# A change to a kernel

A Trainium2 kernel in Tile. Each change is traced through the code before it is run; then its result is given, and at the end why.

## The inputs

From the reference program:

~~~python
D_MODEL = 1024
BATCH = 1
SEQ = 256
DEPTH = 2
DEC_BATCH = 8
DEC_SEQ = 1
PAST_LEN = 1024
PAGE_SIZE = 128
F32 = jnp.float32
RET_HEADS = 4
RET_DK = 128
RET_DV = 128
RET_CHUNK = 128
ROPE_BASE = 10000.0
SSD_HEADS = 16
SSD_HEAD_DIM = 64
SSD_GROUPS = 2
SSD_STATE = 128
SSD_CONV = 4
SSD_CHUNK = 128
SSD_INNER = SSD_HEADS * SSD_HEAD_DIM
SSD_CONV_DIM = SSD_INNER + 2 * SSD_GROUPS * SSD_STATE
SWA_Q_HEADS = 8
SWA_KV_HEADS = 2
SWA_HEAD_DIM = 64
WINDOW = 128
SWA_QBLK = 128
N_BUCKETS = 32
BUCKET_MAX_DIST = 128
D_FF = ((8 * D_MODEL // 3 + 255) // 256) * 256
ALPHA = (2 * DEPTH) ** 0.25
BETA = (8 * DEPTH) ** -0.25
EPS = 1e-5
IN_SIZES = (RET_HEADS * RET_DK, RET_HEADS * RET_DK, RET_HEADS * RET_DV, RET_HEADS * RET_DV,
            SSD_INNER, SSD_CONV_DIM, SSD_HEADS,
            SWA_Q_HEADS * SWA_HEAD_DIM, SWA_KV_HEADS * SWA_HEAD_DIM, SWA_KV_HEADS * SWA_HEAD_DIM,
            3 * D_MODEL)
N_IN = sum(IN_SIZES)
~~~

The reference program's inputs, by name, type and shape:

~~~text
x_prompt: float32 [1, 256, 1024]
x_sample: float32 [8, 1, 1024]
state_ret: float32 [2, 8, 4, 128, 128]
state_ssm: float32 [2, 8, 16, 64, 128]
state_conv: float32 [2, 8, 3, 1536]
cache_swa_k: float32 [2, 8, 128, 2, 64]
cache_swa_v: float32 [2, 8, 128, 2, 64]
w_in: float32 [2, 1024, 8464]
conv_w: float32 [2, 4, 1536]
conv_b: float32 [2, 1536]
dt_bias: float32 [2, 16]
a_log: float32 [2, 16]
d_skip: float32 [2, 16]
ssd_norm_w: float32 [2, 1024]
sinks: float32 [2, 8]
rel_bias: float32 [32, 8]
w_br_ret: float32 [2, 512, 1024]
w_br_ssd: float32 [2, 1024, 1024]
w_br_swa: float32 [2, 512, 1024]
w_out: float32 [2, 1024, 1024]
ln1_g: float32 [2, 1024]
ln1_b: float32 [2, 1024]
ln2_g: float32 [2, 1024]
ln2_b: float32 [2, 1024]
w_ffn_gate: float32 [2, 1024, 2816]
w_ffn_up: float32 [2, 1024, 2816]
w_ffn_down: float32 [2, 2816, 1024]
~~~

## The kernel

This version passes the check below. Parts that the changes do not touch are left out, as marked.

~~~python
import math
from contextlib import ExitStack, nullcontext
import numpy as np
import concourse.bass as bass
import concourse.tile as tile
from concourse import mybir
from concourse._compat import with_exitstack
F32 = mybir.dt.float32
F32R = mybir.dt.float32r
AF = mybir.ActivationFunctionType
ALU = mybir.AluOpType
AX = mybir.AxisListType
PSUM = bass.MemoryType.PSUM
DRAM = bass.MemoryType.DRAM
D = 1024
DEPTH = 2
SEQ = 256
NS = 8
T = SEQ + NS
KB = D // 128
N_IN = 8464
D_FF = 2816
KF = D_FF // 128
ALPHA = (2 * DEPTH) ** 0.25
EPS = 1e-5
PAST = 1024
NEG = -1e30
RSCALE = 128**-0.5
CONV = 1536
QR, KR, VR, GR, ZZ, XBC, DT, QC, KC, GATE = 0, 512, 1024, 1536, 2048, 3072, 4608, 4624, 5136, 5392
def _bucket(dist):
    n, mx = 32, 128
    e = n // 2
    df = np.maximum(dist, 1).astype(np.float32)
    large = e + (np.log(df / np.float32(e)) / np.float32(math.log(mx / e)) * np.float32(n - e)).astype(np.int32)
    return np.where(dist < e, dist, np.minimum(large, n - 1))
# ... lines 37 to 42 left out
    half = 64
# ... lines 44 to 53 left out
    lg = np.log(1.0 - 2.0 ** (-5.0 - np.arange(4)))
# ... lines 55 to 83 left out
    off, cols, at = {}, [], 0
# ... lines 85 to 91 left out
_CST, _OFF = _constants()
LOG_GAMMA = [math.log(1.0 - 2.0 ** (-5.0 - h)) for h in range(4)]
class Kern:
    def __init__(self, ctx, tc, a):
        self.ctx, self.tc, self.nc, self.a = ctx, tc, tc.nc, a
        self.last, self.after = {}, ()
        E = ctx.enter_context
        self.cp = E(tc.tile_pool(name="cp", bufs=1))
        self.xp = E(tc.tile_pool(name="xp", bufs=1))
        self.wp = E(tc.tile_pool(name="wp", bufs=4))
        self.wps, self.nstrip = [self.wp], 0
        self.hp = E(tc.tile_pool(name="hp", bufs=3))
        self.gp = E(tc.tile_pool(name="gp", bufs=4))
        self.psg = E(tc.tile_pool(name="psg", bufs=4, space=PSUM))
        self.psm = E(tc.tile_pool(name="psm", bufs=4, space=PSUM))
        self.dp = E(tc.tile_pool(name="dp", bufs=2, space=DRAM))
    def mm(self, out, lhsT, rhs, start=True, stop=True):
        return self.nc.tensor.matmul(out, lhsT, rhs, start=start, stop=stop).ins
    def tr(self, out, in_):
        k = in_.shape[0]
        self.nc.tensor.transpose(out, in_, self.c("ident")[:k, :k])
    def c(self, name):
        at, n = _OFF[name]
        return self.cst[:, at : at + n]
    def act(self, out, in_, func=AF.Copy, bias=None, scale=1.0, accum=None):
        kw = {}
        if bias is not None:
            kw["bias"] = bias
        if accum is not None:
            kw["accum_out"] = accum
        i = self.nc.scalar.activation(out=out, in_=in_, func=func, scale=scale, **kw)
        self.last[func] = i.ins
        return i.ins
    def tt(self, out, a, b, op):
        return self.nc.vector.tensor_tensor(out=out, in0=a, in1=b, op=op).ins
    def mul(self, out, a, b):
        self.tt(out, a, b, ALU.mult)
    def add(self, out, a, b):
        self.tt(out, a, b, ALU.add)
    def sub(self, out, a, b):
        self.tt(out, a, b, ALU.subtract)
    def stt(self, out, a, s, b, op0, op1):
        return self.nc.vector.scalar_tensor_tensor(out=out, in0=a, scalar=s, in1=b, op0=op0, op1=op1).ins
    def ts(self, out, a, s1, op0, s2=None, op1=None):
        kw = {"op1": op1} if op1 is not None else {}
        self.nc.vector.tensor_scalar(out=out, in0=a, scalar1=s1, scalar2=s2, op0=op0, **kw)
    def dma(self, out, in_):
        return self.nc.gpsimd.dma_start(out, in_).ins
    def ld(self, out, in_):
        self.nc.sync.dma_start(out, in_)
    def pm(self, name):
        return self.psm.tile([128, 512], F32, tag="m", name=name)
    def pg(self, name):
        return self.psg.tile([128, 512], F32, tag="g", name=name)
    def strip(self, pieces, shape, name):
        pool = self.wps[self.nstrip % len(self.wps)]
        self.nstrip += 1
        t = pool.tile([128, 2048], F32, tag="w", bufs=4 if pool is self.wp else 2, name=name)
# ... lines 150 to 154 left out
        for lo, hi, ap in pieces:
# ... lines 156 to 161 left out
    def wsplit(self, raw, shape):
        n = int(np.prod(shape))
        h = self.hp.tile([128, 1024], F32R, tag="wh", name="wh")
        l = self.hp.tile([128, 1024], F32R, tag="wl", name="wl")
        spec = {2: "p (a b) -> p a b", 3: "p (a b c) -> p a b c"}[len(shape)]
        kw = dict(zip("abc", shape))
        kw.pop("abc"[len(shape) - 1])
        hv, lv = h[:, :n].rearrange(spec, **kw), l[:, :n].rearrange(spec, **kw)
        hf = h[:, :n].bitcast(F32).rearrange(spec, **kw)
        self.act(hv, raw)
        self.sub(lv, raw, hf)
        if len(shape) == 3:
            hv = h[:, :n].rearrange("p (a b) -> p a b", a=shape[0])
            lv = l[:, :n].rearrange("p (a b) -> p a b", a=shape[0])
        return hv, lv
    def mm3(self, ps, wh, wl, xh, xl, first, last):
        self.mm(ps, wh, xh, first, False)
        self.mm(ps, wh, xl, False, False)
        self.mm(ps, wl, xh, False, last)
    def xsplit(self, h, l, src):
        self.act(h, src)
        self.sub(l, src, h.bitcast(F32))
    def gemm(self, w, x, ps, first=True, last=True):
        wh, wl = w
        n = len(x)
        for k in range(n):
            self.mm3(ps, wh[:, k], wl[:, k], x[k][0], x[k][1], first and k == 0, last and k == n - 1)
    def gemm_kouter(self, ws, x, pss):
        n = len(x)
        for k in range(n):
            for (wh, wl), ps in zip(ws, pss):
                self.mm3(ps, wh[:, k], wl[:, k], x[k][0], x[k][1], k == 0, k == n - 1)
    def load_x(self):
        nc, a, cp = self.nc, self.a, self.cp
        keep = _OFF["flip"][0]
        self.cst = cp.tile([128, keep], F32, name="cst")
        nc.sync.dma_start(self.cst[:, 0:128], a["cst"][:, 0:128])
        self.xb = [self.xp.tile([128, KB, T + 2], F32R, name=f"x{c}") for c in "hl"]
# ... lines 200 to 203 left out
        nc.sync.dma_start(xt[0], a["x_prompt"][0, 0:128])
        nc.sync.dma_start(xt[1], a["x_prompt"][0, 128:256])
        nc.sync.dma_start(xs, a["x_sample"][:, 0])
        for k in range(KB):
            ps = self.pm("ps_x")
            for c in range(2):
                self.tr(ps[:, c * 128 : (c + 1) * 128], xt[c][:, k * 128 : (k + 1) * 128])
            self.tr(ps[:, SEQ:T], xs[:, k * 128 : (k + 1) * 128])
            self.xsplit(*self.x[k], ps[:, :T])
        self.eps = cp.tile([128, 2], F32, name="eps")
        self.neg = cp.tile([128, 128], F32R, name="neg")
# ... lines 215 to 217 left out
    def load_const(self):
        nc, a = self.nc, self.a
        keep = _OFF["flip"][0]
        nc.sync.dma_start(self.cst[:, 128:], a["cst"][:, 128:keep])
        self.cs0 = self.T2("cs0")[:, : _CST.shape[1] - keep]
        nc.sync.dma_start(self.cs0, a["cst"][:, keep:])
        self.par = [None] * DEPTH
    def params(self, l):
        nc, a, cp = self.nc, self.a, self.cp
        rows = self.T2("par_rows")[:100, :128]
        q = nc.sync.dma_start
        q(rows[0:48], a["conv_w"][l].rearrange("t (b c) -> (t b) c", c=128))
        q(rows[48:60], a["conv_b"][l].rearrange("(b c) -> b c", c=128))
        for n, nm in enumerate(("ln1_g", "ln1_b", "ln2_g", "ln2_b", "ssd_norm_w")):
            q(rows[60 + 8 * n : 68 + 8 * n], a[nm][l].rearrange("(b c) -> b c", c=128))
        ps = self.pm("ps_par")
        self.tr(ps[:, :100], rows)
        t = cp.tile([128, 100], F32, name=f"par{l}")
        self.act(t[:, :60], ps[:, :60], scale=0.5)
        self.act(t[:, 60:], ps[:, 60:100])
        hd = cp.tile([128, 16 + 16 + 8 + 8], F32, name=f"head{l}")
        q(hd[:, 0:16], a["dt_bias"][l].partition_broadcast(128))
        q(hd[:, 16:32], a["a_log"][l].partition_broadcast(128))
        for s in range(2):
            q(
                hd[s * 64 : s * 64 + 64, 32:40],
                a["d_skip"][l].rearrange("(h s) -> s h", s=2)[s].partition_broadcast(64),
            )
        q(hd[:, 40:48], a["sinks"][l].partition_broadcast(128))
        self.act(hd[:, 16:32], hd[:, 16:32], AF.Exp)
        self.par[l] = (t, hd)
    def bias_table(self):
        nc, a, cs0 = self.nc, self.a, self.cs0
        flip, oh, sel = cs0[:, 0:128], cs0[:32, 128:257], cs0[:8, 257:321]
        rb = self.S([32, 8], "rb")
        nc.sync.dma_start(rb, a["rel_bias"])
        yield
        row = self.T2("brow")[:8, :385]
        nc.gpsimd.memset(row[:, :383], NEG)
        nc.sync.dma_start(row[:, 383:385], a["sinks"].rearrange("l h -> h l"))
        ps = self.pm("ps_rb")
        self.mm(ps[:8, :129], rb, oh)
        nc.vector.tensor_copy(out=row[:, 127:256], in_=ps[:8, :129])
        self.bias_s = self.cp.tile([64, 131], F32, name="bias_s")
        ps = self.pm("ps_bs")
        self.mm(ps[:64, :129], sel, row[:, 127:256])
        self.mm(ps[:64, 129:131], sel, row[:, 383:385])
        self.act(self.bias_s, ps[:64, :131])
        scr = self.dp.tile([8, 383], F32, name="scr_bias")
        self.ld(scr, row[:, :383])
        self.bias = self.dp.tile([128, 8, 256], F32, name="bias")
        for _ in range(4):
            yield
        for half in range(2):
            rev = self.T4("brev")[:, :1024]
            self.ld(
                rev.rearrange("p (h j) -> p h j", h=4),
                bass.AP(tensor=scr.tensor, offset=scr.offset + half * 4 * 383, ap=[[1, 128], [383, 4], [1, 256]]),
            )
            fw = self.T4("bfw")[:, :1024]
            for n in range(2):
                ps = self.pm("ps_flip")
                self.mm(ps, flip, rev[:, n * 512 : (n + 1) * 512])
                self.act(fw[:, n * 512 : (n + 1) * 512], ps)
            self.ld(self.bias[:, half * 4 : half * 4 + 4], fw.rearrange("p (h j) -> p h j", h=4))
            yield
    def ln_start(self, l, which):
        self.lnp = self.par[l][0], 60 + 16 * which
        par, g0 = self.lnp
        gb = par[:, g0 : g0 + 16].rearrange("p (b k) -> p k b", b=2)
        h, lo = (t[:, :, T : T + 2] for t in self.xb)
        self.nc.vector.tensor_copy(out=h, in_=gb)
        self.sub(lo, gb, h.bitcast(F32))
        with self.tc.issue_after(self.last[AF.Tanh]):
            self.act(self.rs[:, 0:1], self.eps[:, 0:1], AF.Sqrt)
    def residual(self, m, ps, final=False):
        z, (h, lo) = self.z, self.x[m]
        par, g0 = self.lnp
        self.stt(z[m], h.bitcast(F32), ALPHA, ps, ALU.mult, ALU.add)
        self.stt(z[m], lo.bitcast(F32), ALPHA, z[m], ALU.mult, ALU.add)
        if m == 0:
            self.z0 = self.gp.tile([128, T], F32R, tag="z0", bufs=1, name="z0")
            self.act(self.z0, z[0])
            pc = self.pm("ps_c")
            self.shift(pc[:, :T], True)
            self.add(z[0], z[0], pc[:, :T])
            self.pvar = self.pm("ps_var")
        elif m == 1:
            self.s1 = self.gp.tile([128, T], F32, tag="s1", bufs=1, name="s1")
            self.add(self.s1, z[0], z[1])
        else:
            self.add(self.s1, self.s1, z[m])
        sq = self.gp.tile([128, T], F32, tag="t", name="sq")
        self.act(sq, z[m], AF.Square)
        self.mm(self.pvar[:, :T], self.c("ones"), sq, m == 0, m == KB - 1)
        if not final:
            g = par[:, g0 + m : g0 + m + 1]
            self.act(h, z[m], AF.Copy, scale=g)
            self.stt(lo, z[m], g, h.bitcast(F32), ALU.mult, ALU.subtract)
    def shift(self, ps, first=False):
        self.mm(ps, self.neg, self.z0, first, True)
    def ln_stats(self):
        gp = self.gp
        ps = self.pm("ps_mu")
        self.mu_mm = self.mm(ps[:, :T], self.c("ones"), self.s1)
        nmu = self.nmu = gp.tile([128, T], F32, tag="s1", bufs=1, name="nmu")
        r = self.rstd = gp.tile([128, T], F32, tag="z0", bufs=1, name="rstd")
        v = self.pvar[:, :T]
        self.act(r, ps[:, :T], AF.Square, scale=1.0 / D)
        self.act(nmu, ps[:, :T], scale=-1.0 / D)
        self.stt(v, v, 1.0 / D, r, ALU.mult, ALU.subtract)
        self.rsqrt(r, v, 1.0, 0)
        with self.tc.issue_after(self.last[AF.Sqrt]):
            self.act(self.rs[:, 0:1], self.eps[:, 0:1], AF.Tanh)
    def ln_finish(self, final=False):
        par, g0 = self.lnp
        for k in range(KB):
            z, (h, lo) = self.z[k], self.x[k]
            b = par[:, g0 + 8 + k : g0 + 9 + k]
            self.add(z, z, self.nmu)
            self.stt(z, z, par[:, g0 + k : g0 + k + 1], self.rstd, ALU.mult, ALU.mult)
            if final:
                self.act(z, z, AF.Identity, bias=b)
            else:
                i = self.act(h, z, AF.Identity, bias=b)
                j = self.stt(lo, z, b, h.bitcast(F32), ALU.add, ALU.subtract)
                self.normed = i, j
    def unnormed(self, w, after=True):
        ps = self.pg("ps_z")
        with self.tc.issue_after(self.mu_mm) if after else nullcontext():
            self.gemm(w, self.xw, ps[:, : T + 2])
        wc = self.gp.tile([128, 2], F32, tag="wc", bufs=4, name="wc")
        v = self.gp.tile([128, T], F32, tag="t", name="v")
        self.act(wc, ps[:, T : T + 2])
        self.stt(v, self.nmu, wc[:, 0:1], ps[:, :T], ALU.mult, ALU.add)
        self.mul(v, v, self.rstd)
        self.act(v, v, AF.Identity, bias=wc[:, 1:2])
        return v
    def rsqrt(self, out, v, scale, eps):
        self.act(out, v, AF.Sqrt, bias=self.eps[:, eps : eps + 1], scale=scale)
        self.nc.vector.reciprocal(out=out, in_=out)
    def pump(self, n):
        while n > 0 and self.queue:
            g = self.queue[0]
            try:
                with ExitStack() as es:
                    for i in self.after:
                        es.enter_context(self.tc.issue_after(i))
                    next(g)
            except StopIteration:
                self.queue.pop(0)
            n -= 1
    def drain(self, g):
        while g in self.queue:
            self.pump(1)
    def layer(self, l):
        a, tc = self.a, self.tc
        self.rs = self.gp.tile([128, 8], F32, tag="rs", bufs=1, name="rs")
        self.queue = []
        with ExitStack() as es:
            self.mx = es.enter_context(tc.tile_pool(name=f"mx_{l}", bufs=1, reuse_waits="tile"))
            self.st = self.mx
            self.mixers(l)
        with ExitStack() as es:
            self.fp = es.enter_context(tc.tile_pool(name=f"fp_{l}", bufs=1, reuse_waits="tile"))
            self.st = self.fp
            self.wps, self.nstrip = [self.wp, self.wp, self.fp], 0
            self.ffn(l)
            self.wps = [self.wp]
            if l == DEPTH - 1:
                self.output()
    def slot(self, tag, cols, bufs, name, dt=F32):
        return self.mx.tile([128, cols], dt, tag=tag, bufs=bufs, name=name)
    def E8(self, name):
        return self.xp.tile([128, 8 * T], F32, tag="e8", bufs=2, name=name)
    def E4(self, name):
        return self.slot("e4", 4 * T, 3, name)
    def E2(self, name):
        return self.slot("e2", 2 * T, 1, name)
    def E1(self, name):
        return self.slot("e1", T, 4, name)
    def T8(self, name, dt=F32):
        return self.slot("t8", 8 * T, 3, name, dt)
    def T4(self, name):
        return self.slot("t4", 4 * T, 3, name)
    def T2(self, name):
        return self.slot("t2", 2 * T, 6, name)
    def T1(self, name):
        return self.slot("t1", T, 4, name)
    def ST(self, name):
        return self.slot("stg", 512, 2, name)
    def SI(self, name):
        return self.st.tile([128, 4 * T], F32, tag="in", bufs=2, name=name)
    def SO(self, name):
        return self.st.tile([128, 4 * T], F32, tag="out", bufs=2, name=name)
    def S(self, shape, name, tag=None):
        return self.mx.tile(shape, F32, tag=tag or name, bufs=1, name=name)
    def win(self, l, c0, n):
        return self.a["w_in"][l][:, c0 : c0 + n].rearrange("(k p) c -> p k c", p=128)
    def mixers(self, l):
# ... lines 418 to 420 left out
        def unit(raw, u):
            w = self.wsplit(ucol(raw, u), (8, 128))
            ps = self.pg("ps_u")
            self.gemm(w, self.x, ps[:, :T])
            return ps
        def units(c0, n, name, done, kouter=False, unnormed=False):
            for i in range(0, n, 2):
                raw = self.strip([(0, 128, self.win(l, c0 + i * 128, 256))], (8, 256), name)
# ... lines 429 to 449 left out
        for i in range(2):
# ... lines 451 to 455 left out
            if l == 0 and i == 1:
                self.load_const()
                self.params(0)
                self.queue.append(self.bias_table())
            for u in range(2):
                t = 2 * i + u
                w = self.wsplit(raw[:, :, :, u * 64 : (u + 1) * 64], (8, 2, 64))
# ... lines 463 to 479 left out
        wd = self.hp.tile([128, 1024], F32R, tag="wh", name="wd")
# ... lines 481 to 485 left out
        ps = self.pg("ps_dt")
# ... lines 487 to 502 left out
        half = lambda w, s: w[:, :, s * 512 : s * 512 + 512]
# ... lines 504 to 509 left out
        def gate_y(m, ps):
            zt = self.E1("zt")
            self.silu2(zt, ps[:, :T])
            xm = xs[:, m * T : (m + 1) * T]
            self.mul(xm, xm, zt)
# ... lines 515 to 535 left out
        for s in range(4):
            raw = self.strip([(0, 128, wo[:, :, s * 256 : s * 256 + 256])], (8, 256), "w_o")
            for u in range(2):
# ... lines 539 to 541 left out
                self.gemm(w, mx, ps[:, :T], last=m == 0)
                if m:
                    self.shift(ps[:, :T])
                self.residual(m, ps[:, :T])
        if l + 1 < DEPTH:
            self.params(l + 1)
        self.ln_stats()
    def branch(self, l, gi, kk, load, gen, hl):
# ... lines 550 to 554 left out
        for s in range(2):
            ths = []
            for i in range(2):
                graw = self.strip([(0, 128, self.win(l, GATE + gi * 1024 + (2 * s + i) * 256, 256))], (8, 256), "w_gate")
                for u in range(2):
# ... lines 560 to 562 left out
                    th = self.gp.tile([128, T], F32, tag="th", bufs=5, name="th")
# ... lines 564 to 570 left out
            for u in range(0, 4, per):
# ... lines 572 to 577 left out
                for v in range(per):
# ... lines 579 to 584 left out
                    else:
                        t = self.gp.tile([128, T], F32, tag="t", name="brt")
# ... lines 587 to 589 left out
    def silu2(self, out, ps):
        th = self.gp.tile([128, T], F32, tag="t", name="th2")
        self.act(th, ps, AF.Tanh, scale=0.5)
        self.stt(out, th, 1.0, ps, ALU.add, ALU.mult)
    def rope(self, out, ps):
        sw, t = self.E1("sw"), self.E1("rt")
        self.act(sw[0:64], ps[64:128, :T])
        self.act(sw[64:128], ps[0:64, :T])
        self.mul(t, ps[:, :T], self.c("cos"))
        self.mul(sw, sw, self.c("sin"))
        self.add(out, t, sw)
    def conv_prep(self, l):
        a, par = self.a, self.par[l][0]
        st = self.T8("cst_rows")[:24, :CONV]
        self.ld(st, a["state_conv"][l].rearrange("b t c -> (b t) c"))
        ps = self.pm("ps_conv")
# ... lines 606 to 619 left out
    def conv(self, l, m, ps, out):
        par = self.par[l][0]
        acc, th = self.E1("cacc"), self.E1("cth")
        self.act(acc, ps[:, :T], AF.Identity, bias=par[:, 48 + m : 49 + m], scale=par[:, 36 + m : 37 + m])
        self.act(self.craw[:, :, m], ps[:, 253:256])
        self.act(self.craws[:, :, m], ps[:, 256:264])
        for s in range(1, 4):
            w = par[:, (3 - s) * 12 + m : (3 - s) * 12 + m + 1]
            self.stt(acc[:, s:256], ps[:, 0 : 256 - s], w, acc[:, s:256], ALU.mult, ALU.add)
        self.add(acc[:, 256:264], acc[:, 256:264], self.spre[:, m])
        self.act(th, acc, AF.Tanh)
        self.stt(out, th, 1.0, acc, ALU.add, ALU.mult)
    def ssd(self, l, dtf):
        nc, a = self.nc, self.a
        par, hd = self.par[l]
        xs, bc = self.xs, self.bc
        xs3 = xs.rearrange("p (m t) -> p m t", m=8)
        B = lambda g: bc[:, g * T : (g + 1) * T]
        C = lambda g: bc[:, (2 + g) * T : (3 + g) * T]
        ps = self.pm("ps_craw")
# ... lines 640 to 649 left out
        ps = self.pm("ps_dt")
# ... lines 651 to 659 left out
        self.act(e, e, AF.Exp, scale=-1.0)
        self.ts(s, e, 2.0, ALU.add)
        nc.vector.reciprocal(out=s, in_=s)
# ... lines 663 to 677 left out
        ps = self.pm("ps_cs")
# ... lines 679 to 689 left out
        ps = self.pm("ps_cst")
        self.tr(ps[:32, :128], cs[:, :32])
        cst = self.S([32, 128], "cst_t", "so")
        self.act(cst, ps[:32, :128])
        scr = self.dp.tile([32, 128], F32, tag="scr_cs", name="scr_cs")
# ... lines 695 to 698 left out
        ps = self.pm("ps_pk")
# ... lines 700 to 708 left out
        dd = self.dd = self.gp.tile([128, 2, 8, NS], F32, tag="dd", bufs=1, name="dd")
        self.act(dd.rearrange("p a b c -> p (a b c)"), ps2[:, :128])
        xd = self.xd = self.gp.tile([128, 8, NS], F32, tag="xd", bufs=1, name="xd")
        self.mul(xd, xs3[:, :, SEQ:T], dd[:, 0])
        yield
        ps = self.pm("ps_bct")
# ... lines 715 to 718 left out
        scb = self.scb = self.dp.tile([NS, 512], F32, tag="scr_bc", name="scr_bc")
# ... lines 720 to 723 left out
        ps = self.pm("ps_cbs")
# ... lines 725 to 727 left out
        ps = self.pm("ps_bt")
# ... lines 729 to 772 left out
        def load_state(b):
            s0, bb = self.SI("s0")[:, :1024], self.T1("cb")[:, :256]
            self.ld(
                s0.rearrange("p (m n) -> p m n", m=8),
                a["state_ssm"][l, b].rearrange("(m two) p n -> (two p) m n", two=2),
            )
            self.ld(bb, scb[b, 256:512].partition_broadcast(128))
            loaded.append((s0, bb))
# ... lines 781 to 838 left out
        nc, par, xs = self.nc, self.par[l][0], self.xs
# ... lines 840 to 863 left out
    def swa(self, l):
# ... lines 865 to 870 left out
        ps = self.pm("ps_ct")
# ... lines 872 to 875 left out
        ps = self.pm("ps_cts")
# ... lines 877 to 880 left out
        for src, dst, new, o in ((256, "o_k_p", "o_k_s", 0), (128, "o_v_p", "o_v_s", 128)):
# ... lines 882 to 886 left out
        cl = h4[:, 4 * T :].rearrange("p (t n) -> p t n", t=4)
        self.chl = [(ch[:, t], cl[:, t]) for t in range(4)]
        pos = [self.pm("ps_po0"), self.pm("ps_po1")]
        for half in range(2):
            P = slice(half * 64, half * 64 + 64)
            lg = self.T8("lg")[:, :1536]
            bias = self.T4("bias_t")[:, :1024].rearrange("p (h j) -> p h j", h=4)
            self.ld(bias, self.bias[:, half * 4 : half * 4 + 4])
            for t in range(4):
                h = half * 4 + t
                ps = self.pm("ps_sc")
                self.mm(ps[:, 0:128], qc3[P, t, 0:128], kT[P, 0:128])
                self.mm(ps[:, 128:384], qc3[P, t, 128:256], kT[P, 0:256])
                o = t * 384
                self.stt(lg[:, o : o + 128], ps[:, :128], 0.125, bias[:, t, 128:256], ALU.mult, ALU.add)
                self.stt(lg[:, o + 128 : o + 384], ps[:, 128:384], 0.125, bias[:, t], ALU.mult, ALU.add)
                if t % 2:
                    yield
            mx = self.S([128, 4, 3], f"mx{half}")
            nm = self.S([128, 4, 2], f"nm{half}")
            den = self.S([128, 4, 3], f"den{half}")
            es = self.S([128, 4, 2], f"es{half}")
            sk = sinks[:, half * 4 : half * 4 + 4]
            nc.vector.tensor_reduce(
# ... lines 911 to 918 left out
            for t in range(4):
                o = t * 384
                self.act(lg[:, o : o + 128], lg[:, o : o + 128], AF.Exp, bias=nm[:, t, 0:1], accum=den[:, t, 0:1])
                self.act(lg[:, o + 128 : o + 384], lg[:, o + 128 : o + 384], AF.Exp, bias=nm[:, t, 1:2], accum=den[:, t, 1:2])
            self.add(den[:, :, 0:2], den[:, :, 0:2], es)
            nc.vector.reciprocal(out=den[:, :, 0:2], in_=den[:, :, 0:2])
            nc.vector.tensor_copy(out=den[:, :, 2], in_=den[:, :, 1])
            yield
            lg3 = lg.rearrange("p (c j) -> p c j", j=128)
            self.mul(lg3, lg3, den.rearrange("p t c -> p (t c)").unsqueeze(2).to_broadcast([128, 12, 128]))
            pT = []
            for c in range(3):
                pT.append(self.T2("pT")[:, :512])
# ... lines 932 to 961 left out
        for half in range(2):
            P = slice(half * 64, half * 64 + 64)
# ... lines 964 to 966 left out
        ps = self.pm("ps_ss")
        for b in range(NS):
            self.mm(ps[:64, :129], qv[:, b * 64 : b * 64 + 64], KT3[:, b], b == 0, b == NS - 1)
        lg = self.S([64, 129], "lgs", "lgs")
        self.stt(lg, ps[:64, :129], 0.125, self.bias_s[:, :129], ALU.mult, ALU.add)
        st = self.S([64, 4], "sst")
# ... lines 973 to 978 left out
        self.act(lg, lg, AF.Exp, bias=st[:, 0:1], accum=st[:, 2:3])
        self.add(st[:, 2:3], st[:, 2:3], st[:, 1:2])
        nc.vector.reciprocal(out=st[:, 2:3], in_=st[:, 2:3])
        self.ts(lg, lg, st[:, 2:3], ALU.mult)
        yield
        ps = self.pm("ps_pp")
# ... lines 985 to 995 left out
        ps = self.pm("ps_so")
# ... lines 997 to 1001 left out
        ps = self.pm("ps_sot")
        self.tr(ps[:, :64], so)
        yield
        for half in range(2):
            P = slice(half * 64, half * 64 + 64)
# ... lines 1007 to 1010 left out
    def ret(self, l):
# ... lines 1012 to 1028 left out
        ps = self.pm("ps_vs")
# ... lines 1030 to 1033 left out
        scv = self.scv = self.dp.tile([NS, 512], F32, tag="scr_v", name="scr_v")
        self.ld(scv, vs)
        ps = self.pm("ps_rs")
# ... lines 1037 to 1041 left out
        st = self.ST("rst")
# ... lines 1043 to 1046 left out
        def load_state(h):
            s0 = self.SI("rs0")[:, :1024]
            self.ld(s0.rearrange("p (b v) -> p b v", b=8), a["state_ret"][l][:, h].rearrange("b k v -> k b v"))
            loaded.append(s0)
# ... lines 1051 to 1081 left out
        for i, src in enumerate((qk3[:, 0:4], qk3[:, 4:8], v3)):
            nc.vector.tensor_copy(out=cols[:, i].rearrange("p (h b) -> p h b", h=4), in_=src[:, :, SEQ:T])
        self.ks = self.gp.tile([128, 32], F32, tag="ks", bufs=1, name="ks")
        nc.vector.tensor_copy(out=self.ks, in_=cols[:, 1])
        ps = self.pm("ps_qkv")
# ... lines 1087 to 1099 left out
        bs, mv = self.S([128, 9, 6], "rbs"), self.S([128, 9, 2], "rmv")
# ... lines 1101 to 1108 left out
        rr = self.S([128, 9], "rrr")
        self.rsqrt(rr, mv[:, :, 1], 4.0, 1)
        yield
        ons = self.S([32, 128], "ons", "so")
        on = self.T4("on")
        for c in range(2):
            for h in range(4):
                i = c * 4 + h
                self.ts(
                    on[:, i * 128 : (i + 1) * 128],
                    po[c][:, h * 128 : (h + 1) * 128],
                    mv[:, i, 0:1],
                    ALU.subtract,
                    rr[:, i : i + 1],
                    ALU.mult,
                )
        self.ts(ons, os, mv[:32, 8, 0:1], ALU.subtract, rr[:32, 8:9], ALU.mult)
        yield
# ... lines 1127 to 1132 left out
        ps = self.pm("ps_rts")
# ... lines 1134 to 1141 left out
        yield
    def caches(self, l, after):
        a = self.a
        with self.tc.issue_after(after):
            self.dma(a["o_conv_s"][l][:, 0:2], a["state_conv"][l][:, 1:3])
            for src, dst in (("cache_swa_k", "o_k_s"), ("cache_swa_v", "o_v_s")):
                self.dma(a[dst][l][:, 0:127], a[src][l][:, 1:128])
    def ssm_update(self, l):
        a, dd, xd = self.a, self.dd, self.xd
        def load(b):
            s0, bb = self.SI("s0")[:, :1024], self.fp.tile([128, 256], F32, tag="bb", bufs=2, name="bb")
            self.ld(
                s0.rearrange("p (m n) -> p m n", m=8),
                a["state_ssm"][l, b].rearrange("(m two) p n -> (two p) m n", two=2),
            )
            self.ld(bb, self.scb[b, 0:256].partition_broadcast(128))
            return s0, bb
        nxt = load(0)
        for b in range(NS):
# ... lines 1161 to 1164 left out
            for m in range(8):
                q = slice(m * 128, (m + 1) * 128)
                self.act(sd[:, q], s0[:, q], AF.Copy, scale=dd[:, 1, m, b : b + 1])
                self.stt(sd[:, q], bb[:, (m // 4) * 128 : (m // 4) * 128 + 128], xd[:, m, b : b + 1], sd[:, q], ALU.mult, ALU.add)
            last = self.dma(
                a["o_ssm_s"][l, b].rearrange("(m two) p n -> (two p) m n", two=2),
                sd.rearrange("p (m n) -> p m n", m=8),
            )
            yield
        self.caches(l, last)
    def ret_update(self, l):
        a, scv = self.a, self.scv
        def load(h):
            s0 = self.SI("rs0")[:, :1024]
            vb = self.fp.tile([128, 1024], F32, tag="vb", bufs=1, name="vb")
            self.ld(s0.rearrange("p (b v) -> p b v", b=8), a["state_ret"][l][:, h].rearrange("b k v -> k b v"))
            self.ld(
                vb.rearrange("p (b v) -> p b v", b=8),
                bass.AP(tensor=scv.tensor, offset=scv.offset + h * 128, ap=[[0, 128], [512, 8], [1, 128]]),
            )
            return s0, vb
        for h in range(4):
# ... lines 1187 to 1189 left out
            for b in range(NS):
                q = slice(b * 128, (b + 1) * 128)
                self.stt(sn[:, q], vb[:, q], self.ks[:, h * 8 + b : h * 8 + b + 1], sn[:, q], ALU.mult, ALU.add)
            self.dma(a["o_ret_s"][l][:, h].rearrange("b k v -> k b v"), sn.rearrange("p (b v) -> p b v", b=8))
            yield
    def ffn(self, l):
        a, gp = self.a, self.gp
        wg = a["w_ffn_gate"][l].rearrange("(k p) c -> p k c", p=128)
        wu = a["w_ffn_up"][l].rearrange("(k p) c -> p k c", p=128)
        hh = [self.fp.tile([128, T], F32R, name=f"fh{l}_{f}") for f in range(KF)]
        hl = [self.fp.tile([128, T], F32R, name=f"fl{l}_{f}") for f in range(KF)]
        self.queue.append(self.ssm_update(l))
        self.queue.append(self.ret_update(l))
        for s in range(0, KF, 2):
            cs = slice(s * 128, (s + 2) * 128)
            rg = self.strip([(0, 128, wg[:, :, cs])], (8, 256), "w_fg")
            ru = self.strip([(0, 128, wu[:, :, cs])], (8, 256), "w_fu")
            for u in range(2):
                f = s + u
                uc = slice(u * 128, (u + 1) * 128)
                w1, w2 = self.wsplit(rg[:, :, uc], (8, 128)), self.wsplit(ru[:, :, uc], (8, 128))
                if f < 3:
                    pg, pu = self.unnormed(w1, f > 0), self.unnormed(w2)
                    if f == 2:
                        self.ln_finish()
                        self.after = self.normed
                else:
                    pg, pu = self.pg("ps_fg"), self.pg("ps_fu")
                    self.gemm(w1, self.x, pg[:, :T])
                    self.gemm(w2, self.x, pu[:, :T])
                t = self.fp.tile([128, T], F32, tag="ft", bufs=4, name="ft")
                self.act(t, pg[:, :T], AF.Tanh, scale=0.5)
                self.stt(t, t, 1.0, pg[:, :T], ALU.add, ALU.mult)
                self.mul(t, t, pu[:, :T])
                i = self.act(hh[f], t, scale=0.5)
                j = self.stt(hl[f], t, 0.5, hh[f].bitcast(F32), ALU.mult, ALU.subtract)
                if f >= 2:
                    self.after = i, j
                if f >= 2:
                    self.pump(1)
        self.pump(1000)
        self.after = ()
        self.ln_start(l, 1)
        zt = self.E8("z2")
        self.z = [zt[:, m * T : (m + 1) * T] for m in range(KB)]
        wd = a["w_ffn_down"][l].rearrange("(k p) c -> p k c", p=128)
        x = list(zip(hh, hl))
        for s in range(2):
            pss = [(self.pm if s == 0 else self.pg)("ps_fd") for _ in range(4)]
            for k0, kk in ((0, 8), (8, 8), (16, 6)):
                for i in range(2):
                    c0 = s * 512 + i * 256
                    raw = self.strip([(0, 128, wd[:, k0 : k0 + kk, c0 : c0 + 256])], (kk, 256), "w_fd")
                    for v in range(2):
                        u = 2 * i + v
                        w = self.wsplit(raw[:, :, v * 128 : (v + 1) * 128], (kk, 128))
                        m = 4 * s + u
                        self.gemm(w, x[k0 : k0 + kk], pss[u][:, :T], k0 == 0, k0 == 16 and m == 0)
                        if k0 == 16:
                            if m:
                                self.shift(pss[u][:, :T])
                            self.residual(m, pss[u][:, :T], l == DEPTH - 1)
        self.ln_stats()
        if l == DEPTH - 1:
            self.ln_finish(final=True)
    def output(self):
        a = self.a
        yt = [self.SO(f"yt{c}")[:, :D] for c in range(2)] + [self.SI("yts")[:, :D]]
        for s in range(2):
            for c in range(3):
                ps = self.pm("ps_y")
                n = 128 if c < 2 else NS
                for k in range(4):
                    self.tr(ps[:n, k * 128 : (k + 1) * 128], self.z[4 * s + k][:, c * 128 : c * 128 + n])
                dst = yt[c][:n, s * 512 : (s + 1) * 512]
                if c % 2:
                    self.act(dst, ps[:n])
                else:
                    self.nc.vector.tensor_copy(out=dst, in_=ps[:n])
                o = a["o_y_p"][0, c * 128 : (c + 1) * 128] if c < 2 else a["o_y_s"][:, 0]
                self.nc.sync.dma_start(o[:, s * 512 : (s + 1) * 512], dst)
@with_exitstack
def hybrid_trunk(ctx: ExitStack, tc: tile.TileContext, a):
    k = Kern(ctx, tc, a)
    for l in range(DEPTH):
        k.layer(l)
_INS = [
# ... lines 1277 to 1281 left out
_OUTS = [
# ... lines 1283 to 1288 left out
def kernel(**inputs):
# ... lines 1290 to 1298 left out
    for name, v in given.items():
        v = _np.ascontiguousarray(v)
        arrays[f"in_{name}_dram"] = v
        args[name] = nc.dram_tensor(f"in_{name}_dram", v.shape, _mybir.dt.from_np(v.dtype), kind="ExternalInput").ap()
    for i, (name, shape) in enumerate(_OUTS):
        args[name] = nc.dram_tensor(f"out_{i}_dram", shape, _mybir.dt.float32, kind="ExternalOutput").ap()
# ... lines 1305 to 1309 left out
~~~

## The check

Each version is built for the chip and then run in the instruction-level simulator with its race detector on. The run must end, and the outputs must be finite and agree with the reference within bounds. A version can fail by a data race, a semaphore race, a deadlock, NaN or inf, wrong values, a read of memory that it has not written, or a refusal by the build. The simulator fills memory that was never written with NaN and refuses most reads of bytes that still belong to an earlier tile. Tile gives a tile its slot at its first write; tiles of one tag take their slots in the order in which the code first writes them, while other ready work may be reordered; a deadlock over slots is found when the kernel is built. The race detector takes semaphore waits and drains, with what follows from them, as order. Queue order serves between TensorE's matmuls and transposes, except in the row-tile case below; on another engine it does not order a compute instruction's write after an earlier compute instruction's read, whatever the distance. It also counts as data races, when nothing orders them, two engines on one PSUM bank and 32-partition quadrant, reads included; two matmuls from different row tiles of one tiling mode into one bank and quadrant; and two Pool instructions in which different Q7 cores both read or both write the same 16 partitions, the cores being counted from each operand's start partition. A wait on an engine's compute instruction covers its earlier compute instructions. Most reads of SBUF or PSUM bytes last written under another tensor's name are refused, padding included.

## Change 1, to the kernel above

~~~diff
--- before.py
+++ after.py
@@ -204,7 +204,12 @@
         nc.sync.dma_start(xt[0], a["x_prompt"][0, 0:128])
         nc.sync.dma_start(xt[1], a["x_prompt"][0, 128:256])
         nc.sync.dma_start(xs, a["x_sample"][:, 0])
+        bias = self.bias_table()
+        next(bias)
+        self.queue.append(bias)
         for k in range(KB):
+            if k == KB - 1:
+                self.pump(1)
             ps = self.pm("ps_x")
             for c in range(2):
                 self.tr(ps[:, c * 128 : (c + 1) * 128], xt[c][:, k * 128 : (k + 1) * 128])
@@ -219,8 +224,6 @@
         nc, a = self.nc, self.a
         keep = _OFF["flip"][0]
         nc.sync.dma_start(self.cst[:, 128:], a["cst"][:, 128:keep])
-        self.cs0 = self.T2("cs0")[:, : _CST.shape[1] - keep]
-        nc.sync.dma_start(self.cs0, a["cst"][:, keep:])
         self.par = [None] * DEPTH
     def params(self, l):
         nc, a, cp = self.nc, self.a, self.cp
@@ -247,14 +250,17 @@
         self.act(hd[:, 16:32], hd[:, 16:32], AF.Exp)
         self.par[l] = (t, hd)
     def bias_table(self):
-        nc, a, cs0 = self.nc, self.a, self.cs0
+        nc, a = self.nc, self.a
+        keep = _OFF["flip"][0]
+        cs0 = self.T2("cs0")[:, : _CST.shape[1] - keep]
+        nc.sync.dma_start(cs0, a["cst"][:, keep:])
         flip, oh, sel = cs0[:, 0:128], cs0[:32, 128:257], cs0[:8, 257:321]
         rb = self.S([32, 8], "rb")
         nc.sync.dma_start(rb, a["rel_bias"])
-        yield
         row = self.T2("brow")[:8, :385]
         nc.gpsimd.memset(row[:, :383], NEG)
         nc.sync.dma_start(row[:, 383:385], a["sinks"].rearrange("l h -> h l"))
+        yield
         ps = self.pm("ps_rb")
         self.mm(ps[:8, :129], rb, oh)
         nc.vector.tensor_copy(out=row[:, 127:256], in_=ps[:8, :129])
@@ -266,7 +272,7 @@
         scr = self.dp.tile([8, 383], F32, name="scr_bias")
         self.ld(scr, row[:, :383])
         self.bias = self.dp.tile([128, 8, 256], F32, name="bias")
-        for _ in range(4):
+        for _ in range(6):
             yield
         for half in range(2):
             rev = self.T4("brev")[:, :1024]
@@ -290,7 +296,7 @@
         self.sub(lo, gb, h.bitcast(F32))
         with self.tc.issue_after(self.last[AF.Tanh]):
             self.act(self.rs[:, 0:1], self.eps[:, 0:1], AF.Sqrt)
-    def residual(self, m, ps, final=False):
+    def residual(self, m, ps, sums, final=False):
         z, (h, lo) = self.z, self.x[m]
         par, g0 = self.lnp
         self.stt(z[m], h.bitcast(F32), ALPHA, ps, ALU.mult, ALU.add)
@@ -301,23 +307,39 @@
             pc = self.pm("ps_c")
             self.shift(pc[:, :T], True)
             self.add(z[0], z[0], pc[:, :T])
-            self.pvar = self.pm("ps_var")
+            if final:
+                self.s1 = self.gp.tile([128, T], F32, tag="s1", bufs=1, name="s1")
+                self.act(self.s1, z[0])
         elif m == 1:
-            self.s1 = self.gp.tile([128, T], F32, tag="s1", bufs=1, name="s1")
-            self.add(self.s1, z[0], z[1])
+            if not final:
+                self.s1 = self.gp.tile([128, T], F32, tag="s1", bufs=1, name="s1")
+            self.add(self.s1, self.s1 if final else z[0], z[1])
         else:
             self.add(self.s1, self.s1, z[m])
-        sq = self.gp.tile([128, T], F32, tag="t", name="sq")
-        self.act(sq, z[m], AF.Square)
-        self.mm(self.pvar[:, :T], self.c("ones"), sq, m == 0, m == KB - 1)
-        if not final:
-            g = par[:, g0 + m : g0 + m + 1]
+        if sums is not None:
+            sq = sums if m == 0 else self.gp.tile([128, T], F32, tag="t", name="sq")
+            self.act(sq, z[m], AF.Square)
+            if m:
+                self.add(sums, sums, sq)
+        else:
+            if m == 0:
+                self.pvar = self.pm("ps_var")
+            sq = self.gp.tile([128, T], F32, tag="t", name="sq")
+            self.act(sq, z[m], AF.Square)
+            self.mm(self.pvar[:, :T], self.c("ones"), sq, m == 0, m == KB - 1)
+        g = par[:, g0 + m : g0 + m + 1]
+        if final:
+            self.act(z[m], z[m], AF.Copy, scale=g)
+        else:
             self.act(h, z[m], AF.Copy, scale=g)
             self.stt(lo, z[m], g, h.bitcast(F32), ALU.mult, ALU.subtract)
     def shift(self, ps, first=False):
         self.mm(ps, self.neg, self.z0, first, True)
-    def ln_stats(self):
+    def ln_stats(self, sums=None):
         gp = self.gp
+        if sums is not None:
+            self.pvar = self.pm("ps_var")
+            self.mm(self.pvar[:, :T], self.c("ones"), sums)
         ps = self.pm("ps_mu")
         self.mu_mm = self.mm(ps[:, :T], self.c("ones"), self.s1)
         nmu = self.nmu = gp.tile([128, T], F32, tag="s1", bufs=1, name="nmu")
@@ -329,19 +351,16 @@
         self.rsqrt(r, v, 1.0, 0)
         with self.tc.issue_after(self.last[AF.Sqrt]):
             self.act(self.rs[:, 0:1], self.eps[:, 0:1], AF.Tanh)
-    def ln_finish(self, final=False):
+    def ln_finish(self):
         par, g0 = self.lnp
         for k in range(KB):
             z, (h, lo) = self.z[k], self.x[k]
             b = par[:, g0 + 8 + k : g0 + 9 + k]
             self.add(z, z, self.nmu)
             self.stt(z, z, par[:, g0 + k : g0 + k + 1], self.rstd, ALU.mult, ALU.mult)
-            if final:
-                self.act(z, z, AF.Identity, bias=b)
-            else:
-                i = self.act(h, z, AF.Identity, bias=b)
-                j = self.stt(lo, z, b, h.bitcast(F32), ALU.add, ALU.subtract)
-                self.normed = i, j
+            i = self.act(h, z, AF.Identity, bias=b)
+            j = self.stt(lo, z, b, h.bitcast(F32), ALU.add, ALU.subtract)
+        self.normed = i, j
     def unnormed(self, w, after=True):
         ps = self.pg("ps_z")
         with self.tc.issue_after(self.mu_mm) if after else nullcontext():
@@ -384,8 +403,6 @@
             self.wps, self.nstrip = [self.wp, self.wp, self.fp], 0
             self.ffn(l)
             self.wps = [self.wp]
-            if l == DEPTH - 1:
-                self.output()
     def slot(self, tag, cols, bufs, name, dt=F32):
         return self.mx.tile([128, cols], dt, tag=tag, bufs=bufs, name=name)
     def E8(self, name):
@@ -456,7 +473,6 @@
             if l == 0 and i == 1:
                 self.load_const()
                 self.params(0)
-                self.queue.append(self.bias_table())
             for u in range(2):
                 t = 2 * i + u
                 w = self.wsplit(raw[:, :, :, u * 64 : (u + 1) * 64], (8, 2, 64))
@@ -542,7 +558,7 @@
                 self.gemm(w, mx, ps[:, :T], last=m == 0)
                 if m:
                     self.shift(ps[:, :T])
-                self.residual(m, ps[:, :T])
+                self.residual(m, ps[:, :T], None)
         if l + 1 < DEPTH:
             self.params(l + 1)
         self.ln_stats()
@@ -887,13 +903,14 @@
         cl = h4[:, 4 * T :].rearrange("p (t n) -> p t n", t=4)
         self.chl = [(ch[:, t], cl[:, t]) for t in range(4)]
         pos = [self.pm("ps_po0"), self.pm("ps_po1")]
+        lgs, dens = [], []
         for half in range(2):
             P = slice(half * 64, half * 64 + 64)
             lg = self.T8("lg")[:, :1536]
+            lgs.append(lg)
             bias = self.T4("bias_t")[:, :1024].rearrange("p (h j) -> p h j", h=4)
             self.ld(bias, self.bias[:, half * 4 : half * 4 + 4])
             for t in range(4):
-                h = half * 4 + t
                 ps = self.pm("ps_sc")
                 self.mm(ps[:, 0:128], qc3[P, t, 0:128], kT[P, 0:128])
                 self.mm(ps[:, 128:384], qc3[P, t, 128:256], kT[P, 0:256])
@@ -902,9 +919,12 @@
                 self.stt(lg[:, o + 128 : o + 384], ps[:, 128:384], 0.125, bias[:, t], ALU.mult, ALU.add)
                 if t % 2:
                     yield
+        for half in range(2):
+            lg = lgs[half]
             mx = self.S([128, 4, 3], f"mx{half}")
             nm = self.S([128, 4, 2], f"nm{half}")
-            den = self.S([128, 4, 3], f"den{half}")
+            den = self.S([128, 4, 2], f"den{half}")
+            dens.append(den)
             es = self.S([128, 4, 2], f"es{half}")
             sk = sinks[:, half * 4 : half * 4 + 4]
             nc.vector.tensor_reduce(
@@ -920,12 +940,14 @@
                 o = t * 384
                 self.act(lg[:, o : o + 128], lg[:, o : o + 128], AF.Exp, bias=nm[:, t, 0:1], accum=den[:, t, 0:1])
                 self.act(lg[:, o + 128 : o + 384], lg[:, o + 128 : o + 384], AF.Exp, bias=nm[:, t, 1:2], accum=den[:, t, 1:2])
-            self.add(den[:, :, 0:2], den[:, :, 0:2], es)
-            nc.vector.reciprocal(out=den[:, :, 0:2], in_=den[:, :, 0:2])
-            nc.vector.tensor_copy(out=den[:, :, 2], in_=den[:, :, 1])
-            yield
-            lg3 = lg.rearrange("p (c j) -> p c j", j=128)
-            self.mul(lg3, lg3, den.rearrange("p t c -> p (t c)").unsqueeze(2).to_broadcast([128, 12, 128]))
+            self.add(den, den, es)
+            nc.vector.reciprocal(out=den, in_=den)
+            yield
+            P = slice(half * 64, half * 64 + 64)
+            lq = lg.rearrange("p (t j) -> p t j", t=4)
+            self.mul(lq[:, :, 0:128], lq[:, :, 0:128], den[:, :, 0:1].to_broadcast([128, 4, 128]))
+            self.mul(lq[:, :, 128:384], lq[:, :, 128:384], den[:, :, 1:2].to_broadcast([128, 4, 256]))
+            yield
             pT = []
             for c in range(3):
                 pT.append(self.T2("pT")[:, :512])
@@ -1110,17 +1132,17 @@
         self.rsqrt(rr, mv[:, :, 1], 4.0, 1)
         yield
         ons = self.S([32, 128], "ons", "so")
-        on = self.T4("on")
+        on, nb = self.T4("on"), self.S([128, 9], "nb")
+        self.stt(nb, mv[:, :, 0], -1.0, rr, ALU.mult, ALU.mult)
         for c in range(2):
             for h in range(4):
                 i = c * 4 + h
-                self.ts(
+                self.act(
                     on[:, i * 128 : (i + 1) * 128],
                     po[c][:, h * 128 : (h + 1) * 128],
-                    mv[:, i, 0:1],
-                    ALU.subtract,
-                    rr[:, i : i + 1],
-                    ALU.mult,
+                    AF.Identity,
+                    bias=nb[:, i : i + 1],
+                    scale=rr[:, i : i + 1],
                 )
         self.ts(ons, os, mv[:32, 8, 0:1], ALU.subtract, rr[:32, 8:9], ALU.mult)
         yield
@@ -1166,6 +1188,8 @@
                 q = slice(m * 128, (m + 1) * 128)
                 self.act(sd[:, q], s0[:, q], AF.Copy, scale=dd[:, 1, m, b : b + 1])
                 self.stt(sd[:, q], bb[:, (m // 4) * 128 : (m // 4) * 128 + 128], xd[:, m, b : b + 1], sd[:, q], ALU.mult, ALU.add)
+                if m == 3:
+                    yield
             last = self.dma(
                 a["o_ssm_s"][l, b].rearrange("(m two) p n -> (two p) m n", two=2),
                 sd.rearrange("p (m n) -> p m n", m=8),
@@ -1190,6 +1214,8 @@
             for b in range(NS):
                 q = slice(b * 128, (b + 1) * 128)
                 self.stt(sn[:, q], vb[:, q], self.ks[:, h * 8 + b : h * 8 + b + 1], sn[:, q], ALU.mult, ALU.add)
+                if b == 3:
+                    yield
             self.dma(a["o_ret_s"][l][:, h].rearrange("b k v -> k b v"), sn.rearrange("p (b v) -> p b v", b=8))
             yield
     def ffn(self, l):
@@ -1227,15 +1253,21 @@
                     self.after = i, j
                 if f >= 2:
                     self.pump(1)
-        self.pump(1000)
-        self.after = ()
         self.ln_start(l, 1)
+        final = l == DEPTH - 1
+        sums = self.fp.tile([128, T], F32, name="sums")
         zt = self.E8("z2")
         self.z = [zt[:, m * T : (m + 1) * T] for m in range(KB)]
         wd = a["w_ffn_down"][l].rearrange("(k p) c -> p k c", p=128)
         x = list(zip(hh, hl))
         for s in range(2):
             pss = [(self.pm if s == 0 else self.pg)("ps_fd") for _ in range(4)]
+            if s == 1:
+                self.pump(1000)
+            if s == 1 and final:
+                gr, br = self.fp.tile([128, 1024], F32, tag="vb", bufs=1, name="gr"), self.SI("br")[:, :D]
+                self.ld(gr, a["ln2_g"][l].partition_broadcast(128))
+                self.ld(br, a["ln2_b"][l].partition_broadcast(128))
             for k0, kk in ((0, 8), (8, 8), (16, 6)):
                 for i in range(2):
                     c0 = s * 512 + i * 256
@@ -1245,29 +1277,54 @@
                         w = self.wsplit(raw[:, :, v * 128 : (v + 1) * 128], (kk, 128))
                         m = 4 * s + u
                         self.gemm(w, x[k0 : k0 + kk], pss[u][:, :T], k0 == 0, k0 == 16 and m == 0)
+                        self.pump(1)
                         if k0 == 16:
                             if m:
                                 self.shift(pss[u][:, :T])
-                            self.residual(m, pss[u][:, :T], l == DEPTH - 1)
-        self.ln_stats()
-        if l == DEPTH - 1:
-            self.ln_finish(final=True)
-    def output(self):
-        a = self.a
-        yt = [self.SO(f"yt{c}")[:, :D] for c in range(2)] + [self.SI("yts")[:, :D]]
-        for s in range(2):
-            for c in range(3):
-                ps = self.pm("ps_y")
-                n = 128 if c < 2 else NS
-                for k in range(4):
-                    self.tr(ps[:n, k * 128 : (k + 1) * 128], self.z[4 * s + k][:, c * 128 : c * 128 + n])
-                dst = yt[c][:n, s * 512 : (s + 1) * 512]
-                if c % 2:
-                    self.act(dst, ps[:n])
-                else:
-                    self.nc.vector.tensor_copy(out=dst, in_=ps[:n])
-                o = a["o_y_p"][0, c * 128 : (c + 1) * 128] if c < 2 else a["o_y_s"][:, 0]
-                self.nc.sync.dma_start(o[:, s * 512 : (s + 1) * 512], dst)
+                            self.residual(m, pss[u][:, :T], sums, final)
+                            if final:
+                                self.turn(m)
+        assert not self.queue
+        self.after = ()
+        if final:
+            self.output(sums, gr, br)
+        else:
+            self.ln_stats(sums)
+    CHUNKS = (0, 128, T - 128)
+    def turn(self, m):
+        if m in (0, 6):
+            self.pt = [(self.pm if m == 0 else self.pg)("ps_y") for _ in range(3)]
+            self.pts = self.pts + [self.pt] if m else [self.pt]
+        if m in (4, 5):
+            return
+        for k in (4, 5, 6) if m == 6 else (m,):
+            for c, t0 in enumerate(self.CHUNKS):
+                self.tr(self.pt[c][:, (k % 4) * 128 : (k % 4 + 1) * 128], self.z[k][:, t0 : t0 + 128])
+    def output(self, sums, gr, br):
+        a, nc = self.a, self.nc
+        ps = self.pm("ps_st")
+        for i, src in enumerate((self.s1, sums)):
+            for c, t0 in enumerate(self.CHUNKS):
+                self.mm(ps[:, 3 * i + c : 3 * i + c + 1], src[:, t0 : t0 + 128], self.c("ones")[:, 0:1])
+        st = self.fp.tile([128, 4, 3], F32, name="stat")
+        mu, m2, r, q = (st[:, i] for i in range(4))
+        self.ts(mu, ps[:, 0:3], -1.0 / D, ALU.mult)
+        self.mul(m2, mu, mu)
+        self.stt(r, ps[:, 3:6], 1.0 / D, m2, ALU.mult, ALU.subtract)
+        self.rsqrt(r, r, 1.0, 0)
+        self.mul(q, mu, r)
+        y = [self.SO("yt0")[:, :D], self.SO("yt1")[:, :D], self.SI("yts")[:, :D]]
+        rows = ((a["o_y_p"][0, 0:128], 0), (a["o_y_p"][0, 128:256], 0), (a["o_y_s"][:, 0], 120))
+        cut = [(c, o, lo, slice(lo // 32 * 32, 128), s, slice(s * 512, (s + 1) * 512)) for c, (o, lo) in enumerate(rows) for s in range(2)]
+        for n, (c, o, lo, P, s, f) in enumerate(cut):
+            if n < 3:
+                self.stt(y[c][P, f], gr[P, f], q[P, c : c + 1], br[P, f], ALU.mult, ALU.add)
+            else:
+                self.act(y[c][P, f], gr[P, f], AF.Copy, scale=q[P, c : c + 1])
+                nc.gpsimd.tensor_tensor(out=y[c][P, f], in0=y[c][P, f], in1=br[P, f], op=ALU.add)
+        for c, o, lo, P, s, f in cut:
+            self.stt(y[c][P, f], self.pts[s][c][P], r[P, c : c + 1], y[c][P, f], ALU.mult, ALU.add)
+            nc.sync.dma_start(o[:, f], y[c][lo:128, f])
 @with_exitstack
 def hybrid_trunk(ctx: ExitStack, tc: tile.TileContext, a):
     k = Kern(ctx, tc, a)
~~~

### Trace

1. Hunks in order.
 - `load_x`: creates `bias_table`, runs its first part, and pumps it once at k = 7.
 - `load_const`: `cs0` moves into `bias_table` (tag t2). The first yield moves and the later wait becomes 6 yields.
 - `residual`: new `sums`. The final layer copies z[0] to s1 and scales z by g.
 - `ln_stats`: optional `sums` matmul. `ln_finish` loses its final case.
 - `swa`: two `lg` tiles (t8) before the softmax, and `den` is [128,4,2].
 - `ret`: `on` moves to ScalarE, with new `nb`.
 - Updates: extra yields.
 - `ffn`: pumping continues through the down projection; `gr` (tag vb), `br` (tag in), `turn`, new `output`, Pool adds.

2. Does `bias_table` read anything before its writer? `cs0`, `rb` and `row` are loaded or memset before the first yield. The part pumped at k = 7 writes `row[:, 127:256]` after the memset and then reads it. `cst[:, 0:128]` is not used by it. `flip` is read from the loaded `cs0`. It heads the queue, so `self.bias` is written before a later generator reads it. Where `load_x` is called is left out.

3. `residual`, final, m = 0: z[0] is shifted, s1 copies z[0], `sums` is Square(z[0]), then z[0] is multiplied by g. At m = 1 s1 = s1 + z[1], reading the saved unscaled value. At m = 7 both sums hold eight terms and z[7] is scaled afterwards. In layer 0 m = 1 still reads unscaled z[0], because only h and lo are written there. `sums` is first written at m = 0. The values agree.

4. PSUM slots in tag m at the down projection, s = 0. The four `ps_fd` tiles take all four. At m = 0, k0 = 16, the first `stt` reads pss[0], freeing its slot for `ps_c`; that is freed by the add into z[0], then pt[0] takes it. Can pt[1] and pt[2] deadlock? They need the slots of pss[1] and pss[2], whose last gemms stand later in the code. Those gemms write tiles that already have slots, and residual(1) and residual(2) take no new tag-m tile, so that ready work can go ahead. pt[1] and pt[2] then get their slots, and the cycle does not form.

5. s = 1 uses tag g. At m = 6 pss[0], pss[1] and pss[2] have been read, leaving three slots for the second `ps_y` set; pss[3] keeps the fourth. Transposes for k = 4, 5, 6 go in columns 0, 128, 256 and k = 7 in 384. In tag m three tiles remain and `ps_st` takes the fourth. Each set fits four banks.

6. `output` arithmetic. Chunks start at 0, 128, 136; samples are tokens 256 to 263, rows 120 to 127 of chunk 2. Six one-column matmuls into `ps_st` each start afresh; the Trainium skill's PSUM page states that `first_mm` clears bits and not data, so the earlier columns survive. mu is the negative mean, r the reciprocal deviation, q = mu·r. The sum g·q + b + r·(z·g) is the layer norm. Each VectorE instruction has at most one PSUM tensor, and Pool operands are all SBUF.

7. `gr` takes tag vb after `pump(1000)` has emptied the queue. `br` and `yts` use the two "in" slots, 1024 of 1056 columns. Both have writers before reads: the DMA loads, and the full `stt` or `act` over [P, f].

8. `swa`: two `lg` tiles together with `h4` could fill three t8 slots. Whether another t8 tile is live is decided in left-out lines. `den` columns 0 and 1 multiply 128 and 256 logits as before. `P` is set again in the second loop.

9. `ret`: `nb` = -mean·rr, so the Identity activation yields (x - mean)·rr. It reads mv column 0 on all partitions; `rr` already reads column 1 there, but the fill of column 0 at index 8 is left out and not judged.

10. The updates yield after m = 3 and b = 3; the loops resume on the same tiles. By the `pump(1000)` at s = 1 they are finished, so `assert not self.queue` holds.

11. The new Pool adds: `nc.gpsimd.tensor_tensor(out=y[c][P, f], in0=y[c][P, f], in1=br[P, f], op=ALU.add)`. `cut` is (0,0), (0,1), (1,0), then for Pool (1,1), (2,0), (2,1). For n = 3 P is 0:128, so core 6 serves partitions 96–111 and core 7 serves 112–127. For n = 4 and 5 P is 96:128; counted from start partition 96, core 0 serves 96–111 and core 1 serves 112–127. Different cores thus both read and both write the same 16 partitions. n = 3 and n = 5 even read the same bytes, `br[96:128, 512:1024]`.

12. Does a wait order n = 3 before n = 4? n = 4 waits for the ScalarE copy into y[2] and the load of `br`. Neither depends on the Pool add into y[1]. The tiles y[1] and y[2] differ, and `br` is only read, so no data dependency asks for a wait. ScalarE's copy for n = 4 reads `gr` and `q`, also independent of Pool. Queue order does not help: the Trainium skill's GPSIMD reference says consecutive Pool instructions are no barrier between Q7 cores. The check counts such an unordered pair as a data race.

13. Weighing. The numeric path, PSUM slots and queue close on printed lines; the t8 slots and the column-0 fill remain partly unseen. The one printed fault is the Pool pair with start partitions 0 and 96, which stands unless the builder orders such pairs itself. The forecast is a data race in `output`.

Verdict before the run: it fails with a data race (chance of passing: 38 in 100).

### Result

The version passed the check.

## Why change 1 passed

A near version deadlocked:

~~~text
DeadlockException: Deadlock detected!
Tile vb_13144 (needed by I-13146, InstDMACopy from kernel.py::141) is waiting for a slot of tag 'vb' (without tag= or offset=, a tile's tag is its name) of pool 'fp_1' (bufs=1); all of that tag's slots are held by gr_13071.
Tile yt0_13877 (needed by I-13880, InstTensorScalarPtr from kernel.py::134) is waiting for a slot of tag 'out' of pool 'fp_1' (bufs=2); all of that tag's slots are held by rsn_13147, rsn_13220.
If the tiles on a line above must be live at the same time, raise bufs= for their tag or give some of them another tag.
  line 1352, in kernel: with _tile.TileContext(nc, schedule_with_timeline_sim=True) as tc:
~~~

From that version to this one (the hunks that bear on the fault; 4 others are left out):

~~~diff
--- before.py
+++ after.py
@@ -1253,8 +1257,4 @@
         final = l == DEPTH - 1
         sums = self.fp.tile([128, T], F32, name="sums")
-        if final:
-            gr, br = self.fp.tile([128, 1024], F32, tag="vb", bufs=1, name="gr"), self.SI("br")[:, :D]
-            self.ld(gr, a["ln2_g"][l].partition_broadcast(128))
-            self.ld(br, a["ln2_b"][l].partition_broadcast(128))
         zt = self.E8("z2")
         self.z = [zt[:, m * T : (m + 1) * T] for m in range(KB)]
@@ -1263,4 +1263,10 @@
         for s in range(2):
             pss = [(self.pm if s == 0 else self.pg)("ps_fd") for _ in range(4)]
+            if s == 1:
+                self.pump(1000)
+            if s == 1 and final:
+                gr, br = self.fp.tile([128, 1024], F32, tag="vb", bufs=1, name="gr"), self.SI("br")[:, :D]
+                self.ld(gr, a["ln2_g"][l].partition_broadcast(128))
+                self.ld(br, a["ln2_b"][l].partition_broadcast(128))
             for k0, kk in ((0, 8), (8, 8), (16, 6)):
                 for i in range(2):
~~~

The easiest place to break is tag "vb" (`bufs=1`) in layer 1's down projection, where `gr` shares the single slot with the `vb` tiles of `ret_update`. By the printed yields, `ssm_update` and `ret_update` need 26 pumps (16 + 8, plus two to finish). The `f >= 2` pumps supply 20, so retention loads remain when the down projection starts.

The near version created and loaded `gr` before the `s` loop. Its message shows the ring: `vb_13144` waits for the slot held by `gr_13071`, and `yt0_13877` waits for tag "out", held by `rsn_13147` and `rsn_13220`. `gr` is released only after `output` reads it, and the first such read writes `y[0]`. That write needs an "out" slot, and the `rsn` tiles are likely held by updates that still need `vb`.

Here `if s == 1: self.pump(1000)` stands before the `gr` and `br` lines, so every `vb`, "in" and "out" tile of the updates is written earlier in code order and can be released. The rule is the one given under "The check": tiles of one tag are first written, and so take their slots, in the order in which the code writes them.

`z[0]` is also safe: `self.act(self.s1, z[0])` copies the unscaled sum before `self.act(z[m], z[m], AF.Copy, scale=g)`.

The trace in hindsight. Step 12 went wrong. It said "no data dependency asks for a wait" and took the Pool pair n = 3 and n = 4 as unordered, on the assumption that only a dependency of those operands could bring a wait. Its core count in step 11 is right, and the hazard is real on trn2. The run reported no race, so the detector had an order for the pair. Which wait gives it is not printed, and the pass settles nothing about the chip.

The printed code shows the pair but not the emitted waits, so it supported a doubt, not the leading forecast; step 13 itself noted the builder might order it. Step 7 reached the true risk with "after `pump(1000)` has emptied the queue", but did not ask what an earlier `gr` would block, or follow tag "out" from `rsn` to `yt0`. Step 10's conclusion holds.

To carry over. When a new tile borrows a `bufs=1` tag from a generator that is pumped in pieces, check that the generator is finished before the tile's first write, and follow the other tags its last reader needs.
